# A change to a kernel

A Trainium2 kernel in raw Bass. Each change is traced through the code before it is run; then its result is given, and at the end why.

## The inputs

From the reference program:

~~~python
D_MODEL = 1024
BATCH = 1
SEQ = 512
DEPTH = 2
DEC_BATCH = 8
DEC_SEQ = 1
PAST_LEN = 4096
PAGE_SIZE = 128
GDN_HEADS = D_MODEL // 128
GDN_DK = 128
GDN_DV = 128
GDN_DIM = GDN_HEADS * GDN_DK
CONV_W = 4
GDN_CHUNK = 64
GDN_IN = 4 * GDN_DIM + 2 * GDN_HEADS
MLA_HEADS = D_MODEL // 128
Q_LORA = D_MODEL // 2
KV_LORA = D_MODEL // 4
NOPE_DIM = 128
ROPE_DIM = 64
QK_DIM = NOPE_DIM + ROPE_DIM
V_DIM = 128
MLA_IN = Q_LORA + KV_LORA + ROPE_DIM
ROPE_THETA = 10000.0
ATTN_BLOCK = 128
SOFTMAX_SCALE = QK_DIM ** -0.5
PEER_HEADS = 8
N_KEYS = 128
N_EXPERTS = N_KEYS * N_KEYS
PEER_TOPK = 16
PEER_QDIM = 256
PEER_HALF = PEER_QDIM // 2
PEER_BLOCK = 128
EPS = 1e-6
N_GDN = (DEPTH + 1) // 2
N_MLA = DEPTH // 2
kernel_name = 'hybrid_gdn_mla_peer_step'
~~~

The reference program's inputs, by name, type and shape:

~~~text
x_prompt: float32 [1, 512, 1024]
x_sample: float32 [8, 1, 1024]
cache_latent: float32 [1, 320, 128, 256]
cache_krope: float32 [1, 320, 128, 64]
cache_kscale: float32 [1, 320, 128, 8]
page_table: int32 [8, 32]
state_ssm: float32 [1, 8, 8, 128, 128]
state_conv: float32 [1, 8, 3, 3072]
norm_mix: float32 [2, 1024]
norm_ffn: float32 [2, 1024]
gdn_w_in: float32 [1, 1024, 4112]
gdn_conv_w: float32 [1, 4, 3072]
gdn_a_log: float32 [1, 8]
gdn_dt_bias: float32 [1, 8]
gdn_out_norm: float32 [1, 128]
gdn_w_out: float32 [1, 1024, 1024]
mla_w_in: float32 [1, 1024, 832]
mla_cq_norm: float32 [1, 512]
mla_ckv_norm: float32 [1, 256]
mla_w_uq: float32 [1, 512, 1536]
mla_q_norm: float32 [1, 192]
mla_k_norm: float32 [1, 192]
mla_w_uk: float32 [1, 256, 8, 128]
mla_w_uv: float32 [1, 256, 8, 128]
mla_w_out: float32 [1, 1024, 1024]
peer_w_q: float32 [2, 1024, 2048]
peer_sub_keys: float32 [2, 8, 2, 128, 128]
peer_u: float32 [2, 16384, 1024]
peer_v: float32 [2, 16384, 1024]
~~~

## The kernel

This version passes the check below. Parts that the changes do not touch are left out, as marked.

~~~python
from contextlib import ExitStack
import concourse.bass as bass
from concourse import mybir
ALU = mybir.AluOpType
ACT = mybir.ActivationFunctionType
AX = mybir.AxisListType
F32 = mybir.dt.float32
U32 = mybir.dt.uint32
ds = bass.ds
P = 128
D = 1024
KD = D // P
# ... lines 13 to 15 left out
ROWS = SEQ + NS
H = 8
# ... lines 18 to 21 left out
QL, KL, RD = 512, 256, 64
QK = HD + RD
MIN = QL + KL + RD
PAST = 4096
PAGE = 128
PER = PAST // P
GRP = PAGE // PER
TOPK = 16
NK = 128
# ... lines 31 to 34 left out
C_ID, C_ONE, C_UP, C_STRICT, C_NEG, C_LEVEL = 0, 1, 2, 3, 4, 5
# ... lines 36 to 48 left out
class Core:
    def __init__(self, nc, ctx, ins, outs):
        self.nc, self.ctx, self.i, self.o = nc, ctx, ins, outs
# ... lines 52 to 56 left out
        self.const = self.sbuf(ctx, "const", [P, N_CONST, P])
        self.ident = self.const[:, C_ID, :]
        self.ones = self.const[:, C_ONE, :]
        self.eps = self.sbuf(ctx, "eps", [P, 1])[:, 0:1]
    def sbuf(self, ctx, name, shape, dtype=F32):
        self.n += 1
        return ctx.enter_context(self.nc.sbuf_tensor(f"{name}_{self.n}", shape, dtype))
    def psum(self, ctx, name, shape):
        self.n += 1
        return ctx.enter_context(self.nc.psum_tensor(f"{name}_{self.n}", shape, F32))
class Marks:
    def __init__(self, core, prefix, **per):
        self.core, self.per = core, per
        self.sems = {n: core.nc.alloc_semaphore(f"{prefix}_{n}_{core.phase}") for n in per}
        core.phase += 1
    def __getitem__(self, name):
        return self.sems[name]
    def at(self, name, i, k):
        return self.sems[name], i * self.per[name] + k
    def __enter__(self):
        return self
    def __exit__(self, *error):
        if error[0] is None:
            self.core.nc.clear_and_free_semaphores(list(self.sems.values()))
            self.core.nc.all_engine_barrier()
def rows_of(core, t):
    return (core.x[:, t, :], P) if t < NT else (core.xs[:, :], NS)
def norm(core, gain, xn, xns, xnT):
    nc = core.nc
    T = NT + 1
# ... lines 87 to 143 left out
def part(tile, n, width):
    dims = " ".join("abcd"[:len(tile.shape) - 1])
    flat = tile[:].rearrange(f"p {dims} -> p ({dims})") if len(tile.shape) > 2 else tile
    return flat[:, ds(n * width, width)]
def gdn_in(core, xnT, F, Fs, taps, ba):
    nc = core.nc
    W = 4
    NC, PAD = KINDS * H, CW - 1
    PART = ROWS // 2
    with Marks(core, "gdn", **{f"landed{w}": 16 for w in range(W)}, small=48, made=1, raw=1, sraw=1, kept=1, conved=1, silu=1,
# ... lines 154 to 160 left out
        inp = core.sbuf(ctx, "inp", [P, 2, PAD + ROWS])
# ... lines 162 to 249 left out
def gdn_gate(core, ba, cols, srep, gout):
    nc = core.nc
    N = NT * H
    with Marks(core, "gate", inp=32, step=17, acts=6, summed=2) as s, ExitStack() as ctx:
        inp, step, acts, summed = (s[n] for n in ("inp", "step", "acts", "summed"))
# ... lines 255 to 262 left out
        psum = core.psum(ctx, "sums", [P, 3, 2 * H * NS])
# ... lines 264 to 287 left out
                def then(ins):
                    ins.then_inc(step, 1)
                    n[0] += 1
                    dve.wait_ge(step, n[0])
# ... lines 292 to 354 left out
def gdn_seq(core, F, cols, gout):
# ... lines 356 to 359 left out
    def flat(tile):
        return tile[:, :, :].rearrange("p t c -> p (t c)")
# ... lines 362 to 364 left out
    with Marks(core, "seq", rowed=8, staged=2, summed=2, diff=4, decay=4, masks=4, normed=6, signed=2,
# ... lines 366 to 376 left out
        T, U, X = two("T"), two("U"), two("X")
        S = two("S", (P, NT + 1, P))
# ... lines 379 to 381 left out
        with nc.Block() as block:
# ... lines 383 to 404 left out
            def _(act):
                with act.Fori(0, H // 2) as i:
# ... lines 407 to 424 left out
                    for a in range(2):
                        after(act, at("o_made", i, 2 * (NT - 1) + a + 1))
                        act.activation(X[a][:, :, :], pC[a][:, :, :], ACT.Square).then_inc(s["o_square"], 1)
# ... lines 428 to 431 left out
            def _(pe):
# ... lines 433 to 440 left out
                with pe.Fori(0, H // 2) as i:
                    for a in range(2):
# ... lines 443 to 446 left out
                        pe.matmul(flat(pD[a]), core.ones, flat(rq[a]), start=True, stop=True).then_inc(s["summed"], 1)
                    for a in range(2):
# ... lines 449 to 453 left out
                        turn(pB[a], vT[a]).then_inc(s["turned"], 1)
                    for j in range(LV):
# ... lines 456 to 463 left out
                        for a in range(2):
                            after(pe, at("joined_out", i, 2 * j + a + 1))
                            each(pB[a], X[a], U[a]).then_inc(s["stepped"], 1)
# ... lines 467 to 488 left out
            def _(dve):
                with dve.Fori(0, H // 2) as i:
# ... lines 491 to 496 left out
                    for a in range(2):
                        h = 2 * i + a
                        after(dve, at("summed", i, a + 1), at("o_turned", i, 0))
                        dve.tensor_tensor(flat(kT[a]), part(F, h + H, SEQ), flat(pC[a]), ALU.mult).then_inc(s["normed"], 1)
                        dve.tensor_tensor(flat(qT[a]), part(F, h, SEQ), flat(pD[a]), ALU.mult).then_inc(s["normed"], 1)
# ... lines 502 to 504 left out
                        dve.scalar_tensor_tensor(flat(nA[a]), flat(pB[a]), -1.0, flat(X[a]), ALU.mult, ALU.mult).then_inc(s["signed"], 1)
                    for a in range(2):
# ... lines 507 to 513 left out
                        dve.tensor_tensor(U[a][:, :, :], U[a][:, :, :], mask(C_ID), ALU.add).then_inc(s["seeded"], 1)
# ... lines 515 to 518 left out
                    for j in range(LV):
                        for a in range(2):
                            after(dve, at("stepped", i, 2 * j + a + 1))
                            dve.tensor_tensor(U[a][:, :, :], pB[a][:, :, :], U[a][:, :, :], ALU.add).then_inc(s["grown"], 1)
                    for t in range(NT):
# ... lines 524 to 526 left out
                        for a in range(2):
                            after(dve, at("s_made", i, 2 * t + a + 1), at("stored", i, 0))
                            if t == 0:
                                dve.tensor_copy(S[a][:, 1, :], pD[a][:, 0, :]).then_inc(s["state"], 1)
                            else:
                                after(dve, at("state", i, 2 * (t - 1) + a + 1))
                                dve.scalar_tensor_tensor(S[a][:, t + 1, :], S[a][:, t, :], part(cols, 2 * i + a + (5 * NT * H + t * H), 1),
                                                         pD[a][:, t, :], ALU.mult, ALU.add).then_inc(s["state"], 1)
                    for a in range(2):
                        after(dve, at("o_square", i, a + 1))
                        dve.tensor_reduce(st[a][:, 0, :], X[a][:, :, :], AX.X, ALU.add).then_inc(s["o_stat"], 1)
                        after(dve, at("o_stat", i, 3 * a + 1))
                        dve.tensor_scalar(st[a][:, 1, :], st[a][:, 0, :], 1.0 / HD, EPS, ALU.mult, ALU.add).then_inc(s["o_stat"], 1)
# ... lines 540 to 544 left out
                    for a in range(2):
                        h = 2 * i + a
                        after(dve, at("o_turned", i, a + 1))
                        dve.scalar_tensor_tensor(part(F, h, SEQ), flat(pA[a]), gout[:, 0:1], part(F, h + 3 * H, SEQ), ALU.mult, ALU.mult).then_inc(s["gated"], 1)
            @block.sync
            def _(sp):
                with sp.Fori(0, H // 2) as i:
                    for a in range(2):
                        after(sp, at("state", i, 2 * (NT - 1) + a + 1))
                        sp.dma_start(core.o["ssm_p"][ds(2 * i + a, 1), :, :].rearrange("o k v -> (o k) v"), S[a][:, NT, :]).then_inc(s["stored"], 16)
                sp.wait_ge(s["stored"], 16 * H)
def gdn_dec(core, Fs, srep, gout, os):
    nc = core.nc
    G, N = 4, H * NS
    with Marks(core, "dec", square=3, sums=2, root=2, prep=7, staged=4, landed0=16, landed1=16, u_made=2, tmp=6,
# ... lines 560 to 572 left out
        pS = core.psum(ctx, "pS", [P, 2 * N])
        pU = [core.psum(ctx, "pU", [P, G, P]) for _ in range(2)]
        pO = [core.psum(ctx, "pO", [P, G]) for _ in range(2)]
# ... lines 576 to 578 left out
        with nc.Block() as block:
            @block.sync
            def _(sp):
                def states(i, a):
                    sp.dma_start(S0[a][:, :, :], core.i["state_ssm"][ds((2 * i + a) * G, G), :, :].rearrange("j k v -> k j v")).then_inc(s[f"landed{a}"], 16)
                def turn(i, last):
                    for a in range(2):
# ... lines 586 to 588 left out
                        sp.dma_start(core.o["ssm_s"][ds((2 * i + a) * G, G), :, :].rearrange("j k v -> k j v"), S1[a][:, :, :]).then_inc(s["stored"], 16)
# ... lines 590 to 596 left out
            def _(act):
                act.activation(sq[:, :], f[:, 0:2 * N], ACT.Square).then_inc(s["square"], 1)
                act.wait_ge(s["sums"], 1)
                act.activation(sq[:, :], pS[:, :], ACT.Sqrt, bias=core.eps).then_inc(s["root"], 1)
                act.wait_ge(s["prep"], 5)
                with act.Fori(0, N // G // 2) as i:
                    for a in range(2):
                        apart(act, at("u_made", i, 0))
                        act.activation(nk4[a][:, :], part(nkb, 2 * i + a, G), ACT.Copy).then_inc(s["staged"], 1)
                        act.activation(bv4[a][:, :], part(bv, 2 * i + a, G), ACT.Copy).then_inc(s["staged"], 1)
                    for a in range(2):
                        after(act, at("o_made", i, a + 1))
                        act.activation(part(o, 2 * i + a, G), pO[a][:, :], ACT.Copy).then_inc(s["o_out"], 1)
# ... lines 610 to 614 left out
            def _(pe):
                pe.wait_ge(s["square"], 1)
                pe.matmul(pS[:, :], core.ones, sq[:, :], start=True, stop=True).then_inc(s["sums"], 1)
# ... lines 618 to 631 left out
                pe.matmul(pS[:, 0:N], core.ones, sq[:, 0:N], start=True, stop=True).then_inc(s["sums"], 1)
            @block.vector
            def _(dve):
# ... lines 635 to 642 left out
                with dve.Fori(0, N // G // 2) as i:
                    for a in range(2):
# ... lines 645 to 647 left out
                        dve.tensor_tensor(S1[a][:, :, :], S0[a][:, :, :],
                                          srep[:, 1, :][:, ds(g * G, G)].rearrange("p (j o) -> p j o", o=1).to_broadcast([P, G, P]), ALU.mult).then_inc(s["tmp"], 1)
                        after(dve, at("tmp", i, 3 * a + 2))
                        dve.tensor_tensor(S1[a][:, :, :], S1[a][:, :, :], t1[a][:, :, :], ALU.add).then_inc(s["tmp"], 1)
                dve.wait_ge(s["sums"], 2)
                dve.tensor_scalar(sq[:, 0:N], pS[:, 0:N], 1.0 / HD, EPS, ALU.mult, ALU.add).then_inc(s["post"], 1)
# ... lines 654 to 659 left out
def out_proj(core, rows, weight):
# ... lines 661 to 663 left out
    with Marks(core, "out", landed0=16, landed1=16, made=1, added=1) as s, ExitStack() as ctx:
        w = core.sbuf(ctx, "w", [P, KD, D])
        bank = [core.psum(ctx, "bank", [P, HALF]) for _ in range(B)]
        with nc.Block() as block:
# ... lines 668 to 684 left out
            def _(dve):
                for c in range(2):
                    for t in range(NT + 1):
# ... lines 688 to 691 left out
                        dve.tensor_tensor(x, bank[j % B][:n, :], x, ALU.add).then_inc(s["added"], 1)
# ... lines 693 to 712 left out
        self.pick = sb(ctx, "pick", [n, 2, TOPK])
# ... lines 714 to 716 left out
def top_k(dve, s, name, v, k, scores, counting, index, half):
    n = k.n
    done = [TOP_HALF * half]
    def step(ins):
        ins.then_inc(s[name], 1)
        done[0] += 1
    def then(ins):
        step(ins)
        apart(dve, s.at(name, v, done[0]))
    def best(lots):
        for values, numbers, data, rest in lots:
            last = dve.max(values[:, 0:8], data)
            (then if data is lots[-1][2] else step)(last)
        for values, numbers, data, rest in lots:
            step(dve.max_index(numbers[:, 0:8], values[:, 0:8], data))
        for values, numbers, data, rest in lots:
            last = dve.match_replace(rest, values[:, 0:8], data, -3.0e38)
            (then if data is lots[-1][2] else step)(last)
        for values, numbers, data, rest in lots:
            last = dve.max(values[:, 8:16], rest)
            (then if data is lots[-1][2] else step)(last)
        for values, numbers, data, rest in lots:
# ... lines 739 to 755 left out
        last = dve.tensor_tensor(k.hit[:, p, :, :], wide(k.tabf[:, p, :]),
                                 counting[:n, :].rearrange("p (o b) -> p o b", o=1).to_broadcast([n, TOPK, TOPK]), ALU.is_equal)
        (then if p else step)(last)
    for p in range(2):
        last = dve.tensor_tensor(k.hit[:, p, :, :], k.hit[:, p, :, :], k.sif[:, p:p + 1, :].to_broadcast([n, TOPK, TOPK]), ALU.mult)
# ... lines 761 to 764 left out
def peer(core, xn, xns, xnT, weight, keys, uv):
# ... lines 766 to 769 left out
    with Marks(core, "peer", inp=48, w0=16, w1=16, q_first=2, first_out=2, q_made=2, q_out=4, scored=1, top=TOP_STEPS, exped=1, gate=2, spread=1,
# ... lines 771 to 794 left out
        pS = core.psum(ctx, "pS", [P, 2, NK])
# ... lines 796 to 804 left out
        with nc.Block() as block:
            @block.sync
            def _(sp):
                for p in range(2):
                    sp.dma_start(w[:, p, :, :], weight[p]).then_inc(s[f"w{p}"], 16)
                sp.dma_start(sk[:, :, :], keys).then_inc(s["inp"], 16)
                sp.dma_start(counting[:, :], core.i["counting"]).then_inc(s["inp"], 16)
                sp.dma_start(same[:, :, :], core.i["same"]).then_inc(s["inp"], 16)
                with sp.Fori(1, H) as h:
                    for p in range(2):
                        after(sp, at("q_made", h - 1, p + 1))
                        sp.dma_start(w[:, p, :, :], weight[ds(2 * h + p, 1), :, :, :].rearrange("o p k n -> (o p) k n")).then_inc(s[f"w{p}"], 16)
# ... lines 817 to 834 left out
            def _(act):
                def queries(h, p, start=0):
# ... lines 837 to 839 left out
                    act.activation(q[:, p, start:SEQ], pq[:, start:], ACT.Copy).then_inc(s["q_out"], 1)
                    act.activation(q[:, p, SEQ:], pqs[:, :], ACT.Copy).then_inc(s["q_out"], 1)
# ... lines 842 to 844 left out
                for p in range(2):
                    after(act, (s["q_first"], p + 1))
                    act.activation(q[:, p, 0:P], po[p][:, 0:P], ACT.Copy).then_inc(s["first_out"], 1)
# ... lines 848 to 850 left out
                def head(h, first, last):
                    for t in range(NT):
# ... lines 853 to 855 left out
                        for g in range(GRPS):
# ... lines 857 to 859 left out
                            for c in range(GRP_C * g, GRP_C * g + GRP_C):
                                if c == RING or c == 0:
                                    after(act, at("pv", u, c - RING + GRP_C) if c or t or not first else (s["pv"], 0))
                                act.activation(diag[:, c % RING, :], gated[a][:, c, :], ACT.Copy, scale=hg[a][:, c:c + 1]).then_inc(s["diag"], 1)
# ... lines 864 to 874 left out
            def _(dve):
# ... lines 876 to 887 left out
                dve.wait_ge(s["inp"], 48)
# ... lines 889 to 891 left out
                def add(u, t):
                    after(dve, at("pv", u, TOPK))
                    dve.tensor_tensor(core.x[:, t, :], po[t % 2][:, :], core.x[:, t, :], ALU.add).then_inc(s["added"], 1)
                def head(h, first, last):
                    for t in range(NT):
                        u, a = NT * h + t, t % 2
                        more = not (last and t == NT - 1)
                        for c in range(TOPK):
# ... lines 900 to 920 left out
                            if c == 13 and t == 2:
# ... lines 922 to 924 left out
                                dve.tensor_scalar(part(sgate, h, TOPK), ks.e[:, :], ks.z[:, 1:2], None, ALU.mult).then_inc(s["sgate"], 1)
# ... lines 926 to 938 left out
                dve.tensor_tensor(core.xs[:, :], po[0][:NS, :], core.xs[:, :], ALU.add).then_inc(s["sadded"], 1)
            @block.tensor
            def _(pe):
# ... lines 942 to 959 left out
                pe.wait_ge(s["inp"], 48)
# ... lines 961 to 963 left out
                def head(h, first, last_head):
                    for t in range(NT):
# ... lines 966 to 972 left out
                        if last_head and t == NT - 1:
                            pe.wait_ge(s["sgate"], 2 * H)
                            pe.transpose(pT[:, 0, 0:NS], sidx[:, :], core.const[:NS, C_ID, 0:NS])
                            pe.transpose(pT[:, 1, 0:NS], sgate[:, :], core.const[:NS, C_ID, 0:NS]).then_inc(s["flip"], 1)
# ... lines 977 to 1013 left out
def mla_in(core, xnT, lat, kr, cqT, ckvT, krTs, cos, sin):
    nc = core.nc
    T = NT + 1
    HR = RD // 2
    with Marks(core, "min", w_q=16, w_k=16, gain=64, proj=1, square=2, mean=1, root=1, inv=1, normed=2, rope=4, turned=1, copied=3,
# ... lines 1019 to 1032 left out
        with nc.Block() as block:
            @block.sync
            def _(sp):
# ... lines 1036 to 1039 left out
                sp.dma_start(gk[:, :], core.i["g_ckv"].to_broadcast([P, KL])).then_inc(s["gain"], 16)
# ... lines 1041 to 1049 left out
            def _(pe):
                pe.wait_ge(s["w_q"], 16)
                for t in range(T + 1):
# ... lines 1053 to 1062 left out
                    if t:
# ... lines 1064 to 1073 left out
                        last.then_inc(s["turned"], 1)
            @block.scalar
            def _(act):
                for t in range(T + 1):
                    if t < T:
# ... lines 1079 to 1083 left out
                        act.activation(junk[:n, QL:], pk[t % 2][:n, 0:KL], ACT.Square, accum_out=st[:n, t, 0, 1:2]).then_inc(s["square"], 1)
                        after(act, at("mean", t, 1))
                        act.activation(st[:n, t, 1, :], st[:n, t, 1, :], ACT.Sqrt).then_inc(s["root"], 1)
                    if t:
# ... lines 1088 to 1090 left out
                        act.activation(cqT[:, :, P * u:P * u + n], pt[:, :, :n], ACT.Copy).then_inc(s["copied"], 1)
                        act.activation(ckvT[:, :, P * u:P * u + n], pu[:, 0:2, :n], ACT.Copy).then_inc(s["copied"], 1)
                        act.activation(krTs[:, :], pu[:RD, 2, 0:NS] if u == NT else core.const[:RD, C_ID, 0:NS], ACT.Copy).then_inc(s["copied"], 1)
# ... lines 1094 to 1096 left out
            def _(dve):
                dve.wait_ge(s["gain"], 64)
                for t in range(T):
# ... lines 1100 to 1102 left out
                    dve.tensor_scalar(st[:n, t, 1, 1:2], st[:n, t, 0, 1:2], 1.0 / KL, EPS, ALU.mult, ALU.add).then_inc(s["mean"], 1)
# ... lines 1104 to 1107 left out
                    dve.scalar_tensor_tensor(lat[:n, t, :], pk[t % 2][:n, 0:KL], st[:n, t, 2, 1:2], gk[:n, :], ALU.mult, ALU.mult).then_inc(s["normed"], 1)
# ... lines 1109 to 1115 left out
def mla_qkv(core, lat, kr, cqT, ckvT, cos, sin, q, kn, kr8, v, ksc, wuv):
    nc = core.nc
    T = NT + 1
    QW = H * QK
    with Marks(core, "qkv", w_k=16, w_v=16, w_q=16, gain=32, gains=1, q_made=1, q_out=1, k_made=1, v_made=1, v_out=1, k_square=2, q_square=1, rope=4, stat=11,
# ... lines 1121 to 1135 left out
        with nc.Block() as block:
# ... lines 1137 to 1164 left out
            def _(act):
                for t in range(T):
                    n = P if t < NT else NS
                    if t < NT:
                        after(act, at("v_made", t, 1))
                        act.activation(v[:n, t, :, :], pv[:n, :, :], ACT.Copy).then_inc(s["v_out"], 1)
# ... lines 1171 to 1176 left out
                    act.activation(q[:n, t, :, :], pq[:n, :].rearrange("p (h d) -> p h d", h=H), ACT.Copy).then_inc(s["q_out"], 1)
# ... lines 1178 to 1182 left out
            def _(dve):
                dve.wait_ge(s["gain"], 32)
                dve.tensor_tensor(g[:, 2, :], g[:, 0, :], g[:, 1, :], ALU.mult).then_inc(s["gains"], 1)
                for t in range(T):
# ... lines 1187 to 1190 left out
                    dve.tensor_reduce(st[:n, 0, :], sqk[:n, :, :], AX.X, ALU.add).then_inc(s["stat"], 1)
                    after(dve, at("stat", t, 1))
                    dve.tensor_scalar(st[:n, 1, :], st[:n, 0, :], krs[:n, t:t + 1], 1.0 / QK, ALU.add, ALU.mult).then_inc(s["stat"], 1)
                    after(dve, at("stat", t, 2))
                    dve.tensor_scalar(st[:n, 1, :], st[:n, 1, :], EPS, None, ALU.add).then_inc(s["stat"], 1)
# ... lines 1196 to 1202 left out
                    dve.tensor_scalar(st[:n, 2, :], st[:n, 2, :], -0.5, 1.5, ALU.mult, ALU.add).then_inc(s["stat"], 1)
# ... lines 1204 to 1221 left out
                    dve.tensor_reduce(st[:n, 3, :], sq[:n, :, :], AX.X, ALU.add).then_inc(s["stat"], 1)
                    after(dve, at("stat", t, 9))
                    dve.tensor_scalar(st[:n, 4, :], st[:n, 3, :], 1.0 / QK, EPS, ALU.mult, ALU.add).then_inc(s["stat"], 1)
# ... lines 1225 to 1230 left out
def mla_seq(core, q, kn, kr8, v, oT):
    nc = core.nc
    with Marks(core, "att", q_staged=4, k_staged=6, q_turned=2, k_turned=2, q_copied=4, k_copied=4, scored=2 * NT, low=2 * NT, exped=2 * NT,
# ... lines 1234 to 1237 left out
        qn, qr, knh, krh, vh = (two(n, (P, NT, w)) for n, w in (("qn", P), ("qr", RD), ("knh", P), ("krh", RD), ("vh", P)))
# ... lines 1239 to 1246 left out
        with nc.Block() as block:
# ... lines 1248 to 1255 left out
            def _(act):
                with act.Fori(0, H // 2) as i:
                    for a in range(2):
                        apart(act, at("q_turned", i, 0))
                        act.activation(qn[a][:, :, :], head(q, 2 * i + a, 0, HD), ACT.Copy).then_inc(s["q_staged"], 1)
                        act.activation(qr[a][:, :, :], head(q, 2 * i + a, HD, QK), ACT.Copy).then_inc(s["q_staged"], 1)
                    for a in range(2):
                        after(act, at("q_turned", i, a + 1))
                        act.activation(qnT[a][:, :], bank[a][0][:, :], ACT.Copy).then_inc(s["q_copied"], 1)
                        act.activation(qrT[a][:, :], bank[a][1][:RD, :], ACT.Copy).then_inc(s["q_copied"], 1)
# ... lines 1266 to 1271 left out
                    for t in range(0, NT, 2):
                        for a in range(2):
                            after(act, at("p_turned", i, 2 * t + a + 1))
                            act.activation(pT[a][:, t, 0:P * (t + 1)], bank[a][t][:, 0:P * (t + 1)], ACT.Copy).then_inc(s["p_even"], 1)
                    for a in range(2):
                        apart(act, at("summed", i, a + 1))
                        act.activation(part(oT, 2 * i + a, SEQ), bank[a][0][:, :], ACT.Copy).then_inc(s["out"], 1)
            @block.vector
            def _(dve):
                with dve.Fori(0, H // 2) as i:
# ... lines 1282 to 1285 left out
                    for t in range(NT):
                        for a in range(2):
                            after(dve, at("scored", i, 2 * t + a + 1))
                            dve.tensor_reduce(st[a][:, 0, t:t + 1], bank[a][t][:, 0:P * (t + 1)], AX.X, ALU.max, negate=True).then_inc(s["low"], 1)
# ... lines 1290 to 1301 left out
            def _(pe):
                def turn(out, src, width):
                    for t in range(NT):
                        last = pe.transpose(out[:width, P * t:P * t + P], src[:, t, 0:width], core.ident)
                    return last
                with pe.Fori(0, H // 2) as i:
                    for a in range(2):
                        after(pe, at("q_staged", i, 2 * a + 2), at("out", i, 0))
                        turn(bank[a][0], qn[a], HD)
                        turn(bank[a][1], qr[a], RD).then_inc(s["q_turned"], 1)
# ... lines 1312 to 1314 left out
                    for t in range(NT):
                        n = P * (t + 1)
                        for a in range(2):
# ... lines 1318 to 1323 left out
                            pe.matmul(out[:, rows], core.ident, core.const[:, C_NEG, :], start=False, stop=True).then_inc(s["scored"], 1)
                    for t in range(NT):
                        for a in range(2):
                            after(pe, at("p_done", i, 2 * t + a + 1))
                            for j in range(t + 1):
                                last = pe.transpose(bank[a][t][:, P * j:P * j + P], p[a][:, t, P * j:P * j + P], core.ident)
                            last.then_inc(s["p_turned"], 1)
                    for a in range(2):
                        after(pe, at("p_even", i, NT - 2 + a + 1), at("p_odd", i, NT - 2 + a + 1))
                        for t in range(NT):
                            for j in range(t + 1):
                                last = pe.matmul(bank[a][0][:, P * t:P * t + P], vh[a][:, j, :], pT[a][:, t, P * j:P * j + P], start=j == 0, stop=j == t)
                        last.then_inc(s["summed"], 1)
def mla_dec(core, q, ckvT, krTs, ksc, wuv, os):
# ... lines 1338 to 1347 stand in the diff
        at = s.at
        wukT = core.sbuf(ctx, "wukT", [P, H, KL])
        ptab = core.sbuf(ctx, "ptab", [P, NS], mybir.dt.int32)
        rest = core.sbuf(ctx, "rest", [P, 1])
        ptf = core.sbuf(ctx, "ptf", [P, NS + 2])
        idx = [core.sbuf(ctx, "idx", [P, 1], U32) for _ in range(2)]
        c = [core.sbuf(ctx, "c", [P, PER, KL]) for _ in range(2)]
        kr = [core.sbuf(ctx, "kr", [P, PER, RD]) for _ in range(2)]
        ks = [core.sbuf(ctx, "ks", [P, PER, H]) for _ in range(2)]
# ... lines 1357 to 1365 stand in the diff
        krep = core.sbuf(ctx, "krep", [P, N])
        cT = [core.sbuf(ctx, "cT", [P, 2, BQ, P]) for _ in range(2)]
        rT = [core.sbuf(ctx, "rT", [P, BQ // 2, P]) for _ in range(2)]
# ... lines 1369 to 1381 stand in the diff
        def flat(tile):
            return tile[:, :, :].rearrange("p a b -> p (a b)")
        def before(i, a):
            return (i, 0) if a else (i - 1, 1)
        def turns(eng, turn):
            turn(0, True)
            with eng.Fori(1, TURNS) as i:
                turn(i, False)
        with nc.Block() as block:
            @block.sync
            def _(sp):
                with nc.allow_non_contiguous_dma(reason="a page number for each partition"):
                    for r in range(GRP):
                        sp.dma_start(ptab[r:P:GRP, :], core.i["page_table"].rearrange("b g -> g b")).then_inc(s["inp"], 16)
                sp.dma_start(rest[:, :], core.i["rest"]).then_inc(s["inp"], 16)
                sp.dma_start(wukT[:, :, :], core.i["w_ukT"]).then_inc(s["inp"], 16)
            @block.gpsimd
            def _(pool):
                def gather(a, *lots):
                    for dst, src, name in lots:
                        pool.indirect_dma_start(out=flat(dst[a]), out_offset=None, in_=core.i[src],
# ... lines 1403 to 1413 left out
                        apart(pool, at("pv", i - 1, a + 1))
                        gather(a, latents)
            @block.scalar
            def _(act):
                def soften(i, a):
                    after(act, at(f"soft{a}", i, 7))
                    act.activation(S[a][:, :, :], S[a][:, :, :], ACT.Exp).then_inc(s["exped"], 1)
# ... lines 1421 to 1427 stand in the diff
                            after(act, at("flip", i, NG * a + g + 1))
                            act.activation(cT[g % 2][:, 0, :, :], b0[g % 2][:, :, :], ACT.Copy).then_inc(s["half0"], 1)
                            act.activation(rT[g % 2][:, :, :], b2[:, :, :], ACT.Copy).then_inc(s["keyr"], 1)
                            if a or not first:
                                if g == 3:
                                    soften(*before(i, a))
                                if g == 6:
# ... lines 1435 to 1438 left out
            @block.tensor
            def _(pe):
                pe.wait_ge(s["inp"], 96)
                eye = core.const[:NS, C_ID, 0:NS]
                for h in range(H):
                    pe.transpose(pM[:, NS * h:NS * h + NS], q[:NS, NT, h, 0:HD], eye)
                for h in range(H):
# ... lines 1446 to 1463 stand in the diff
                        pe.transpose(b1[g % 2][:, j, :], c[a][:, BQ * g + j, P:], core.ident)
                    if g or a or not isinstance(i, int):
                        after(pe, at("keyr", i, NG * a + g))
                    for j in range(BQ // 2):
                        last = pe.transpose(b2[:, j, :], kr[a][:, BQ * g + 2 * j:BQ * g + 2 * j + 2, :].rearrange("p j r -> p (j r)"), core.ident)
# ... lines 1469 to 1482 stand in the diff
                        after(pe, (s[f"lc{a}"], i * 16 + 16), (s[f"lr{a}"], i * 16 + 16))
                    if n or not first:
                        after(pe, at("half0", i, n - 1), at("half1", i, n - 1))
                    flips(i, a, g)
                    if n or not first:
                        after(pe, at("half0", i, n), at("half1", i, n), at("keyr", i, n), at("lined", i, n - 1))
                        if g == 1:
                            after(pe, at("staged", i, 2 * a + 2))
# ... lines 1491 to 1497 left out
                            last.then_inc(s["scored"], 1)
                def maximum(i, a):
                    after(pe, at(f"soft{a}", i, 2), at("o", i, 3 * a))
                    pe.transpose(pM[:H, 0:P], m[a][:, 0, :], core.ident).then_inc(s["maxed"], 1)
                def spread_maximum(i, a):
                    after(pe, at(f"soft{a}", i, 4))
                    pe.matmul(pM[:, M_SPREAD], core.ones[:H, :], mx[a][:, 1:1 + H], start=True, stop=True).then_inc(s["spread"], 1)
# ... lines 1505 to 1517 stand in the diff
                        for g in range(NG):
                            step(i, a, g, first)
                            if a or not first:
                                {2: maximum, 3: spread_maximum, 4: values, 7: sums}.get(g, lambda i, a: None)(*before(i, a))
                turns(pe, turn)
                after(pe, at("half0", TURNS, 0), at("half1", TURNS, 0), at("keyr", TURNS, 0), at("lined", TURNS, -1))
                scores(1, NG - 1)
                back(NG - 2)
                after(pe, at("lined", TURNS, 0))
# ... lines 1527 to 1530 left out
                for h in range(H):
                    for e in range(2):
                        last = pe.matmul(pO[:, NS * h:NS * h + NS], wuv[:, e, HD * h:HD * h + HD], olat[:, e, :, h], start=e == 0, stop=e == 1)
                last.then_inc(s["final"], 1)
            @block.vector
            def _(dve):
                done = [0]
                def then(ins):
                    ins.then_inc(s["step"], 1)
                    done[0] += 1
                    dve.wait_ge(s["step"], done[0])
                def number(v, a):
                    dve.tensor_copy(idx[a][:, :], part(ptf, v, 1)).then_inc(s["idx"], 1)
# ... lines 1544 to 1549 stand in the diff
                for a in range(2):
                    number(a, a)
                dve.wait_ge(s["turned"], 1)
                then(dve.tensor_copy(qnT[:, :, :], pM[:, 0:N].rearrange("p (h b) -> p h b", h=H)))
                then(dve.tensor_copy(qr2[:RD, 0:NS, 0, :], pS[:RD, H:2 * H, :].rearrange("p h b -> p b h")))
                then(dve.tensor_copy(qr2[RD:, 0:NS, 1, :], pS[RD:, 0:H, :].rearrange("p h b -> p b h")))
                dve.wait_ge(s["lat_made"], 1)
                for e in range(2):
                    then(dve.tensor_copy(qlat[:, e, 0:NS, :], pO[:, e * N:e * N + N].rearrange("p (h b) -> p b h", h=H)))
                for e in range(2):
                    then(dve.tensor_tensor(prod[:, e, :, :], qlat[:, e, 0:NS, :], ckvT[:, e, T0:T0 + NS].rearrange("p (b o) -> p b o", o=1).to_broadcast([P, NS, H]), ALU.mult))
                then(dve.tensor_tensor(prod[:RD, 2, :, :], qr2[:RD, 0:NS, 0, :], krTs[:, :].rearrange("p (b o) -> p b o", o=1).to_broadcast([RD, NS, H]), ALU.mult))
                then(dve.tensor_tensor(spread[:, :, :], core.const[:NS, C_ID, 0:NS].rearrange("p (b o) -> p b o", o=1).to_broadcast([NS, NS, H]),
                                       ksc[:NS, NT:NT + 1, :].to_broadcast([NS, NS, H]), ALU.mult))
                dve.wait_ge(s["self_made"], 1)
# ... lines 1565 to 1575 stand in the diff
                    return m[a][:, k:k + 1, :].to_broadcast([P, PER, H])
                def largest(i, a):
                    after(dve, at("scored", i, a + 1), (s[f"lk{a}"], i * 16 + 16), at("pv", i, 0))
                    soft(a, dve.scalar_tensor_tensor(flat(S[a]), flat(pS), SCALE, flat(ks[a]), ALU.mult, ALU.mult))
                    after(dve, at(f"soft{a}", i, 1))
                    soft(a, dve.tensor_reduce(m[a][:, 0, :], S[a][:, :, :].rearrange("p j h -> p h j"), AX.X, ALU.max))
                def over_all(i, a):
                    after(dve, at("maxed", i, a + 1))
                    soft(a, dve.tensor_reduce(mx[a][:, 0:1], pM[:H, 0:P], AX.X, ALU.max))
                    after(dve, at(f"soft{a}", i, 3))
                    soft(a, dve.tensor_scalar(mx[a][:, 1:1 + H], core.const[:H, C_ID, 0:H], mx[a][:, 0:1], None, ALU.mult))
                def lowered(i, a):
                    after(dve, at("spread", i, a + 1))
                    soft(a, dve.tensor_tensor(m[a][:, 1, :], pM[:, M_SPREAD], part(sself, 2 * i + a, H), ALU.max))
                    after(dve, at(f"soft{a}", i, 5))
                    soft(a, dve.tensor_tensor(m[a][:, 2, :], part(sself, 2 * i + a, H), m[a][:, 1, :], ALU.subtract))
                    soft(a, dve.tensor_tensor(S[a][:, :, :], S[a][:, :, :], minus(a, 1), ALU.subtract))
                def summed(i, a):
                    after(dve, at("exped", i, 2 * a + 2))
                    soft(a, dve.tensor_reduce(m[a][:, 4, :], S[a][:, :, :].rearrange("p j h -> p h j"), AX.X, ALU.add))
                def divided(i, a):
                    after(dve, at("v_turned", i, a + 1))
                    soft(a, dve.tensor_tensor(m[a][:, 5, :], pM[:, M_SUM], m[a][:, 3, :], ALU.add))
                    after(dve, at(f"soft{a}", i, 9))
                    soft(a, dve.reciprocal(m[a][:, 5, :], m[a][:, 5, :]))
                    for e in range(2):
                        dve.scalar_tensor_tensor(part(olat, e * NS + 2 * i + a, H), m[a][:, 3, :], part(ckvT, e * ROWS + T0 + 2 * i + a, 1),
                                                 pM[:, P + (2 + e) * H:P + (3 + e) * H], ALU.mult, ALU.add).then_inc(s["o"], 1)
                    after(dve, at(f"soft{a}", i, 10), at("o", i, 3 * a + 2))
                    both = olat[:, :, ds(2 * i + a, 1), :].rearrange("p e o h -> p e (o h)")
                    dve.tensor_tensor(both, both, m[a][:, 5:6, :].to_broadcast([P, 2, H]), ALU.mult).then_inc(s["o"], 1)
                def turn(i, first):
                    for a in range(2):
                        for g in range(NG):
                            after(dve, at("flip", i, NG * a + g + 1))
                            dve.tensor_copy(cT[g % 2][:, 1, :, :], b1[g % 2][:, :, :]).then_inc(s["half1"], 1)
# ... lines 1612 to 1626 left out
                dve.tensor_copy(os[:, :], pO[:, 0:N]).then_inc(s["step"], 1)
def load(core):
    nc = core.nc
    with Marks(core, "load", all=48, eps=1) as s, nc.Block() as block:
        @block.sync
        def _(sp):
            sp.dma_start(core.const[:, :, :], core.i["const"]).then_inc(s["all"], 16)
# ... lines 1634 to 1708 left out
        core = Core(nc, ctx, ins, outs)
# ... lines 1710 to 1731 left out
        "const": c(np.stack([np.broadcast_to(t, (P, P)).astype(np.float32) for t in tiles], 1)),
# ... lines 1733 to 1759 left out
def kernel(**inputs):
# ... lines 1761 to 1765 left out
    ins = {n[3:]: nc.dram_tensor(n, a.shape, mybir.dt.from_np(a.dtype), kind="ExternalInput").ap() for n, a in arrays.items()}
# ... lines 1767 to 1776 left out
~~~

## The check

Each version is built for the chip and then run in the instruction-level simulator with its race detector on. The run must end, and the outputs must be finite and agree with the reference within bounds. A version can fail by a data race, a semaphore race, a deadlock, NaN or inf, wrong values, a read of memory that it has not written, or a refusal by the build. The simulator fills memory that was never written with NaN and refuses most reads of bytes that still belong to an earlier tile.

## Change 1, to the kernel above

~~~diff
--- before.py
+++ after.py
@@ -1338,10 +1338,11 @@
     nc = core.nc
     N = NS * H
     BQ = 4
+    COLS = P // BQ
     NG = PER // BQ
     T0 = SEQ
     TURNS = NS // 2
-    with Marks(core, "pag", inp=96, step=15, turned=1, lat_made=1, self_made=1,
+    with Marks(core, "pag", inp=96, step=17, turned=1, lat_made=1, self_made=1,
                idx=2, lc0=16, lc1=16, lr0=16, lr1=16, lk0=16, lk1=16,
                flip=2 * NG, half0=2 * NG, half1=2 * NG, keyr=2 * NG, dotted=2 * NG, lined=2 * NG, staged=4, scored=2, soft0=10, soft1=10, maxed=2, spread=2, exped=4,
                pv=2, v_out=2, v_turned=2, o=6, final=1) as s, ExitStack() as ctx:
@@ -1357,9 +1358,10 @@
         qnT = core.sbuf(ctx, "qnT", [P, H, NS])
         qr2 = core.sbuf(ctx, "qr2", [P, NS + 1, 2, H])
         qlat = core.sbuf(ctx, "qlat", [P, 2, NS + 1, H])
-        ql = [core.sbuf(ctx, "ql", [P, 2, H]) for _ in range(2)]
-        qr = [core.sbuf(ctx, "qr", [P, 2, H]) for _ in range(2)]
-        lines = [core.sbuf(ctx, "lines", [H, BQ, P]) for _ in range(2)]
+        ql = [core.sbuf(ctx, "ql", [P, 2, COLS]) for _ in range(2)]
+        qr = [core.sbuf(ctx, "qr", [P, 2, COLS]) for _ in range(2)]
+        lines = [core.sbuf(ctx, "lines", [P, P]) for _ in range(2)]
+        pick = core.sbuf(ctx, "pick", [P, COLS])
         prod = core.sbuf(ctx, "prod", [P, 3, NS, H])
         spread = core.sbuf(ctx, "spread", [NS, NS, H])
         sself = core.sbuf(ctx, "sself", [P, N])
@@ -1369,13 +1371,13 @@
         S = [core.sbuf(ctx, "S", [P, PER, H]) for _ in range(2)]
         m = [core.sbuf(ctx, "m", [P, 6, H]) for _ in range(2)]
         mx = [core.sbuf(ctx, "mx", [H, 1 + H]) for _ in range(2)]
-        vs = core.sbuf(ctx, "vs", [H, KL])
+        vs = core.sbuf(ctx, "vs", [P, KL])
         olat = core.sbuf(ctx, "olat", [P, 2, NS, H])
         b0 = [core.psum(ctx, "b0", [P, BQ, P]) for _ in range(2)]
         b1 = [core.psum(ctx, "b1", [P, BQ, P]) for _ in range(2)]
         b2 = core.psum(ctx, "b2", [P, BQ // 2, P])
         pS = core.psum(ctx, "pS", [P, PER, H])
-        pL = core.psum(ctx, "pL", [P, BQ, P])
+        pL = core.psum(ctx, "pL", [P, P])
         pMO = core.psum(ctx, "pMO", [P, P + 4 * H + KL])
         pM, pO = pMO[:, 0:P + 4 * H], pMO[:, P + 4 * H:]
         M_SPREAD, M_SUM, M_VALUE = (slice(P + k * H, P + (k + w) * H) for k, w in ((0, 1), (1, 1), (2, 2)))
@@ -1421,7 +1423,7 @@
                     act.activation(m[a][:, 3, :], m[a][:, 2, :], ACT.Exp).then_inc(s["exped"], 1)
                 def value_out(i, a):
                     after(act, at("pv", i, a + 1), at("v_turned", i, a))
-                    act.activation(vs[:, :], pO[:H, :], ACT.Copy).then_inc(s["v_out"], 1)
+                    act.activation(vs[:, :], pO[:, :], ACT.Copy).then_inc(s["v_out"], 1)
                 def turn(i, first):
                     for a in range(2):
                         for g in range(NG):
@@ -1446,18 +1448,18 @@
                     pe.transpose(pS[:, h, :], q[:NS, NT, h, QK - P:QK], eye)
                     last = pe.transpose(pS[:RD, H + h, :], q[:NS, NT, h, HD:QK], eye)
                 last.then_inc(s["turned"], 1)
-                pe.wait_ge(s["step"], 8)
+                pe.wait_ge(s["step"], 13)
                 for h in range(H):
                     for e in range(2):
                         last = pe.matmul(pO[:, e * N + NS * h:e * N + NS * h + NS], wukT[:, h, P * e:P * e + P], qnT[:, h, :], start=True, stop=True)
                 last.then_inc(s["lat_made"], 1)
-                pe.wait_ge(s["step"], 14)
+                pe.wait_ge(s["step"], 19)
                 own = pS[:, 0:NS, :].rearrange("p b h -> p (b h)")
                 pe.matmul(own, core.ones, prod[:, 0, :, :].rearrange("p b h -> p (b h)"), start=True, stop=False)
                 pe.matmul(own, core.ones, prod[:, 1, :, :].rearrange("p b h -> p (b h)"), start=False, stop=False)
                 pe.matmul(own, core.ones[:RD, :], prod[:RD, 2, :, :].rearrange("p b h -> p (b h)"), start=False, stop=True)
                 pe.matmul(pM[:, 0:N], core.ones[:NS, :], spread[:, :, :].rearrange("p b h -> p (b h)"), start=True, stop=True).then_inc(s["self_made"], 1)
-                pe.wait_ge(s["step"], 16)
+                pe.wait_ge(s["step"], 21)
                 def flips(i, a, g):
                     for j in range(BQ):
                         pe.transpose(b0[g % 2][:, j, :], c[a][:, BQ * g + j, 0:P], core.ident)
@@ -1469,14 +1471,14 @@
                     last.then_inc(s["flip"], 1)
                 def scores(a, g):
                     for e in range(2):
-                        pe.matmul(pL[:H, :, :].rearrange("p j c -> p (j c)"), ql[a][:, e, :], cT[g % 2][:, e, :, :].rearrange("p j c -> p (j c)"), start=e == 0, stop=False)
-                    for e in range(2):
-                        last = pe.matmul(pL[:H, e:BQ:2, :], qr[a][:, e, :], rT[g % 2][:, :, :], start=False, stop=e == 1)
+                        for j in range(BQ):
+                            pe.matmul(pL[COLS * j:COLS * j + COLS, :], ql[a][:, e, :], cT[g % 2][:, e, j, :], start=e == 0, stop=False)
+                    for j in range(BQ):
+                        last = pe.matmul(pL[COLS * j:COLS * j + COLS, :], qr[a][:, j % 2, :], rT[g % 2][:, j // 2, :], start=False, stop=True)
                     last.then_inc(s["dotted"], 1)
                 def back(g):
-                    for j in range(BQ):
-                        last = pe.transpose(pS[:, BQ * g + j, :], lines[g % 2][:, j, :], core.const[:H, C_ID, 0:H])
-                    return last
+                    return pe.matmul(pS[:, BQ * g:BQ * g + BQ, :], lines[g % 2][:, :],
+                                     core.ident.rearrange("p (j c) -> p j c", c=COLS)[:, :, 0:H], start=True, stop=True)
                 def step(i, a, g, first):
                     n = NG * a + g
                     if g == 0:
@@ -1505,13 +1507,14 @@
                 def values(i, a):
                     after(pe, at("exped", i, 2 * a + 2), at("v_out", i, a))
                     for j in range(PER):
-                        last = pe.matmul(pO[:H, :], S[a][:, j, :], c[a][:, j, :], start=j == 0, stop=j == PER - 1)
+                        b = COLS * (j % BQ)
+                        last = pe.matmul(pO[b:b + H, :], S[a][:, j, :], c[a][:, j, :], start=j < BQ, stop=j >= PER - BQ)
                     last.then_inc(s["pv"], 1)
                 def sums(i, a):
                     after(pe, at(f"soft{a}", i, 8), at("v_out", i, a + 1))
                     pe.matmul(pM[:, M_SUM], core.ones, m[a][:, 4, :], start=True, stop=True)
                     for e in range(2):
-                        last = pe.transpose(pM[:, P + (2 + e) * H:P + (3 + e) * H], vs[:, P * e:P * e + P], core.const[:H, C_ID, 0:H])
+                        last = pe.matmul(pM[:, P + (2 + e) * H:P + (3 + e) * H], vs[:, P * e:P * e + P], pick[:, 0:H], start=True, stop=True)
                     last.then_inc(s["v_turned"], 1)
                 def turn(i, first):
                     for a in range(2):
@@ -1544,6 +1547,10 @@
                 then(dve.memset(qr2[:, :, :, :], 0.0))
                 then(dve.memset(qlat[:, :, :, :], 0.0))
                 then(dve.memset(ptf[:, :], 0.0))
+                for a in range(2):
+                    then(dve.memset(ql[a][:, :, :], 0.0))
+                    then(dve.memset(qr[a][:, :, :], 0.0))
+                then(dve.tensor_reduce(pick[:, :], core.ident.rearrange("p (j c) -> p c j", c=COLS), AX.X, ALU.add))
                 dve.wait_ge(s["inp"], 96)
                 then(dve.tensor_copy(ptf[:, 0:NS], ptab[:, :]))
                 then(dve.scalar_tensor_tensor(ptf[:, 0:NS], ptf[:, 0:NS], float(GRP), rest[:, 0:1].to_broadcast([P, NS]), ALU.mult, ALU.add))
@@ -1565,11 +1572,11 @@
                 then(dve.tensor_copy(krep[:, :], pM[:, 0:N]))
                 then(dve.scalar_tensor_tensor(sself[:, :], pS[:, 0:NS, :].rearrange("p b h -> p (b h)"), SCALE, krep[:, :], ALU.mult, ALU.mult))
                 def stage(v, a):
-                    dve.tensor_copy(ql[a][:, :, :], qlat[:, :, ds(v, 1), :].rearrange("p e o h -> p e (o h)")).then_inc(s["staged"], 1)
-                    dve.tensor_copy(flat(qr[a]), part(qr2, v, 2 * H)).then_inc(s["staged"], 1)
+                    dve.tensor_copy(ql[a][:, :, 0:H], qlat[:, :, ds(v, 1), :].rearrange("p e o h -> p e (o h)")).then_inc(s["staged"], 1)
+                    dve.tensor_copy(qr[a][:, :, 0:H], qr2[:, ds(v, 1), :, :].rearrange("p o e h -> p (o e) h")).then_inc(s["staged"], 1)
                 def line(i, n):
                     after(dve, at("dotted", i, n))
-                    dve.tensor_copy(lines[(n - 1) % 2][:, :, :], pL[:H, :, :]).then_inc(s["lined"], 1)
+                    dve.tensor_copy(lines[(n - 1) % 2][:, :], pL[:, :]).then_inc(s["lined"], 1)
                 def soft(a, ins):
                     ins.then_inc(s[f"soft{a}"], 1)
                 def minus(a, k):
~~~

### Trace

1. Hunks, in order.
 - Marks: `COLS = P // BQ` = 32; `step` goes from 15 to 17.
 - `ql`, `qr` widen to [P, 2, 32]; `lines` becomes [P, P]; `pick` [P, 32] is new.
 - `vs` goes from [H, KL] to [P, KL]; PSUM `pL` from [P, 4, 128] to [P, 128].
 - `value_out` copies `pO[:, :]` in place of `pO[:H, :]`.
 - Tensor queue waits on `step` move 8→13, 14→19, 16→21.
 - `scores` writes four 32-partition strips of `pL`; `back` is one matmul into `pS`.
 - `values` spreads the `PER` positions of each partition over four strips of `pO`; `sums` multiplies `vs` by `pick`.
 - Vector queue: four memsets and one reduce build `ql`, `qr`, `pick`.
 - `stage` and `line` take the new shapes.

2. Do the `step` counts agree? Each `then` adds one and waits for it. The prologue does 3 memsets (qr2, qlat, ptf), then 2 × 2 new memsets, the reduce (8), two ptf operations (10), then `qnT` and two `qr2` copies: 13. `wait_ge(step, 13)` is therefore met after `qnT`, which the `wukT` matmuls read. Two qlat copies, two prod products, the third product and `spread` make 19. `krep` and `sself` make 21. All three waits match. The 15→17 figure only scales `at`, and no printed line calls `at("step", ...)`; the waits here are absolute.

3. Space. Per partition `ql` and `qr` add 4 × 192 = 768 bytes, `pick` adds 128, `lines` drops 2 × 1536 = 3072, and `vs` keeps 1024 bytes per partition. The total falls. In PSUM `pL` shrinks; the set still counts as eight bank-sized places (two `b0`, two `b1`, `b2`, `pS`, `pL`, `pMO`) if each tensor takes a bank. How the raw allocator packs a smaller `pL` is not printed.

4. `pick` by hand. `ident` viewed as p (j c) → p c j and reduced over the innermost j gives `pick[p, c]` = 1 where p % 32 == c, otherwise 0. All 128 × 32 entries are written, and `core.const` is loaded in an earlier phase. The tensor queue reads it only after step 21. Closed.

5. `scores`. For e = 0, j = 0: output `pL[0:32, :]`, stationary `ql[a][:, 0, :]` [128, 32], moving `cT[...][:, 0, 0, :]` [128, 128], start=True. j = 3 writes partitions 96:128. Starts are 0, 32, 64, 96, legal column tiles. Would the start of j = 1 clear strip 0's partial sum? The Trainium skill, on the PSUM page, makes the zero region the bank × the quadrants written, so strips are independent. Then e = 1 accumulates, and `qr[a][:, j % 2, :]` against `rT[:, j // 2, :]` closes each strip. Position j = 2k + e lay in `pL[:H, e:BQ:2]` with rT index k before, so j = 3 pairs qr half 1 with rT 1: the same product.

6. Are the added stationary columns defined? `ql` and `qr` are memset whole, and `stage` writes only `[:, :, 0:H]`. Columns 8..31 stay 0, so strip rows 8..31 of `pL` are written with 0. `line` copies all 128 rows, every one written. The `qr2` view merges a size-1 dim with a size-2 dim: [P, 2, 8] on both sides. Memsets precede staging on the same queue with a wait each.

7. `back(0)`: `lines[0]` [128, 128] stationary, moving the identity columns 32j + 0..7, [128, 4, 8]. The output at (p, j, h) is `lines[32j + h, p]`, matching `pS[:, 4g + j, h]`; 32 output columns fit. Contraction covers rows 8..31 of each strip, which are 0 and finite. The waits on `lined` around `back` and `scores` keep their form, so reuse of `lines` and `pL` still rests on `dotted` and `lined`.

8. `values`. For j = 0..3, b = 0, 32, 64, 96, start=True; j = 4 returns to b = 0 and accumulates; j = 28..31 stop. Each write names `pO[b:b + H, :]`, partitions 0..7, 32..39, 64..71, 96..103. Stationary `S[a][:, j, :]` has 8 columns, so only those rows receive data. The strips are separate quadrants, and all accumulation is inside one call, so no start cuts another open group. The four partial sums together cover the 32 positions of each partition.

9. `value_out` now does `act.activation(vs[:, :], pO[:, :], ACT.Copy)`: 128 partitions × 256 columns. Who writes partitions 8..31, 40..63, 72..95, 104..127? `values` never does. The remaining writers of `pO` before the first read are the `lat_made` matmuls: `pO[:, e * N + NS * h: ... + NS]`, with NS = 8, N = 64, e up to 1, which covers columns 0..127 on all partitions. Columns 128..255 of those 96 partitions have no writer. The `olat` matmuls into `pO` come after all turns. `pM` writes end at column 160 of `pMO`, where `pO` begins.

10. Could an unseen line fill them? The vector prologue is accounted for by the count in step 2, with no PSUM memset. The tensor prologue is printed apart from line 1445, which lies inside the loop of `pS` transposes. The left-out lines 1491 to 1497 are inside `step`, next to scoring; nothing printed hints at a write of `pO`. A matmul with start=True clears bits, not data, and setting bits on inactive partitions leaves the data untouched, as the PSUM page of the Trainium skill says. So the old content is really read.

11. What is that content? `mla_seq` and `gdn_seq` have full-bank tensors, so these bytes plausibly hold finite numbers of an earlier tensor rather than the NaN fill. `sums` contracts `vs` over all 128 partitions with `pick[:, 0:H]`; the leftover rows meet zero weights (p % 32 ≥ 8), so finite leftovers would vanish arithmetically and NaN would spread. The numerical result alone might survive. The check, however, also refuses a read of bytes still belonging to an earlier tensor, and of memory not written. The read by `value_out` touches 96 partitions × 128 columns of exactly that kind, at its first execution. Before the change it read only `pO[:H, :]`, all written by `values`.

12. Remaining places. `sums`: out `pM[:, 176:192]` in two 8-column pieces, stationary `vs[:, 128e: +128]`, K = 128; the sum over strips yields the total over four partial sums, transposed, as wanted. Its start clears bits in the `pMO` bank, but the `values` group there has ended. `value_out` still waits on `pv` and `v_turned`, and `values` on `v_out`, so ordering is intact.

13. Weighing. Counts, shapes, strip positions and ordering hold. The one fault is the widened read of `pO`, met on every schedule in the first `value_out`. Forecast: refusal of that read as unwritten or stale bytes. The uncertainty is whether leftover PSUM from an earlier phase in raw code is refused; if it is only read as finite data, the zeros of `pick` cancel it and the version passes. NaN comes third, if that bank was never filled.

Verdict before the run: it reads memory that it has not written, or goes out of bounds (chance of passing: 36 in 100).

### Result

The version read memory that it had not written, or went out of bounds.

~~~text
RuntimeError: Attempt to read data for psum tensor pMO_317 (id: 65) accessed memory that's potentially conflicting with
  - bank_271 (line 66, 
~~~

## Trying a fix

Steps 9 to 11 found this fault: `value_out` reads all of `pO`, a slice of `pMO_317`, though 96 partitions of columns 128 to 255 had no writer. The message, cut after "(line 66, ", names `bank_271` as the earlier holder. One ordered memset gives those bytes a writer.

~~~diff
--- before.py
+++ after.py
@@ -1449,10 +1449,10 @@
                     last = pe.transpose(pS[:RD, H + h, :], q[:NS, NT, h, HD:QK], eye)
                 last.then_inc(s["turned"], 1)
-                pe.wait_ge(s["step"], 13)
+                pe.wait_ge(s["step"], 14)
                 for h in range(H):
                     for e in range(2):
                         last = pe.matmul(pO[:, e * N + NS * h:e * N + NS * h + NS], wukT[:, h, P * e:P * e + P], qnT[:, h, :], start=True, stop=True)
                 last.then_inc(s["lat_made"], 1)
-                pe.wait_ge(s["step"], 19)
+                pe.wait_ge(s["step"], 20)
                 own = pS[:, 0:NS, :].rearrange("p b h -> p (b h)")
                 pe.matmul(own, core.ones, prod[:, 0, :, :].rearrange("p b h -> p (b h)"), start=True, stop=False)
@@ -1460,5 +1460,5 @@
                 pe.matmul(own, core.ones[:RD, :], prod[:RD, 2, :, :].rearrange("p b h -> p (b h)"), start=False, stop=True)
                 pe.matmul(pM[:, 0:N], core.ones[:NS, :], spread[:, :, :].rearrange("p b h -> p (b h)"), start=True, stop=True).then_inc(s["self_made"], 1)
-                pe.wait_ge(s["step"], 21)
+                pe.wait_ge(s["step"], 22)
                 def flips(i, a, g):
                     for j in range(BQ):
@@ -1558,4 +1558,5 @@
                     number(a, a)
                 dve.wait_ge(s["turned"], 1)
+                then(dve.memset(pO[:, :], 0.0))
                 then(dve.tensor_copy(qnT[:, :, :], pM[:, 0:N].rearrange("p (h b) -> p h b", h=H)))
                 then(dve.tensor_copy(qr2[:RD, 0:NS, 0, :], pS[:RD, H:2 * H, :].rearrange("p h b -> p b h")))
~~~

The memset stands after `turned`, so the first transposes into `pMO` have ended, and the `wukT` matmuls wait for count 14. Later waits become 20 and 22. Rows outside the strips then hold zeros or finite `lat_made` products, which `pick` multiplies by zero. No space is added. The remaining risks are a left-out wait on `step` and a fault in `sums` or the strip accumulation that the refused read hid; neither looks likely. Chance of passing: 85 in 100.

The patched version passed the check.

The pass confirms that the widened read lacked a writer, and the patch cures this: columns 128 to 255 between the strips are now zeroed before `value_out` reads them. It does not show what those bytes held before, and the patched version was not run on a chip. A wait that counts the memset is needed before the `wukT` matmuls, since they overwrite part of the cleared range; the memset is the eleventh step, so the old count of 13 would have covered it too. Nothing of the change is given up, and the printed lines show no other place to mend.

## Why change 1 failed

The rule is the check's own: it refuses most reads of bytes still belonging to an earlier tile, and this copy's read is one of them. The PSUM page of the Trainium skill adds that a start clears bits, not data, so `values` does not clean the rows between its strips. Before the change, `value_out` copied the same 8 rows that `values` had written.

On a chip (not run), finite leftovers would also meet those zeros and vanish, while a NaN or inf would spread. What the old bank holds is not printed.

The trace in hindsight. The forecast was right; step 9 decided it, and its 96 partitions by 128 columns recount correctly.

Step 12 is false: "`pM[:, 176:192]`". With P = 128 and H = 8 the two pieces are columns 144:152 and 152:160, the last sixteen of `pM`.

Step 10 is false: "printed apart from line 1445". That line is printed; it is the second `for h in range(H):`, and its body stands in the diff, so the tensor prologue holds no unseen writer.

Step 11 guessed "full-bank tensors" for two phases whose PSUM declarations are left out. The result settles step 13's doubt whether leftovers are refused. Neither it nor the pass of the patched version settles what values lay there.

To carry over. When a matmul's output is spread over 32-partition strips and a later copy is widened to all 128 partitions, list who wrote every row and column between the strips; zero weights downstream do not make that read legal for the check.
